# A change to a kernel

A Trainium2 kernel in raw Bass. Each change is traced through the code before it is run; then its result is given, and at the end why.

## The inputs

From the reference program:

~~~python
D_MODEL = 1024
BATCH = 1
SEQ = 256
DEPTH = 2
CHUNK = 64
MEM_LEN = 256
Q_BLOCK = 128
N_MIXERS = 2
DA_HEADS = 6
DA_HEAD_DIM = 64
DA_WIDTH = DA_HEADS * 2 * DA_HEAD_DIM
HG_HEADS = 6
HG_KEY_DIM = 128
HG_VAL_DIM = 128
HG_KEY_WIDTH = HG_HEADS * HG_KEY_DIM
HG_VAL_WIDTH = HG_HEADS * HG_VAL_DIM
MEM_HEADS = 4
MEM_HEAD_DIM = 64
MEM_WIDTH = MEM_HEADS * MEM_HEAD_DIM
MIX_WIDTH = DA_WIDTH + MEM_WIDTH
D_FF_DENSE = 2816
N_EXPERTS = 8
TOP_K = 2
D_FF_EXPERT = 3584
EPS = 1e-6
MASK_VALUE = -1e30
N_A = (DEPTH + 1) // 2
N_B = DEPTH // 2
F32 = jnp.float32
DEPTH_2 = 1
D_MIX = D_MODEL
GLA_HEADS = 4
GLA_DV = (D_MIX // 2) // GLA_HEADS
GLA_DK = GLA_DV // 2
GLA_GATE_RANK = 16
GLA_TAU = 16.0
GLA_CHUNK = 64
MOBA_HEADS = 8
MOBA_HD = (D_MIX - GLA_HEADS * GLA_DV) // MOBA_HEADS
MOBA_BLOCK = 256
MOBA_TOPK = 3
MOBA_QCHUNK = 8
REL_BUCKETS = 32
REL_MAX_DIST = 128
D_FF = 4 * D_MODEL
N_ADA = 6
GLA_QK_W = GLA_HEADS * GLA_DK
GLA_V_W = GLA_HEADS * GLA_DV
D_IN = sum(IN_WIDTHS)
def setup_inputs(seed=0):
    out = dict(first_inputs(seed))
    for name, value in second_inputs(seed + 1).items():
        if name != "x":
            out[name + "_2"] = value
    return out
def setup_inputs(seed=0):
    import zlib
    import numpy as np
    out = dict(_drawn_inputs(seed))
    spreads = {}
    factors = {'a_lam_k1': 3.059,
     'a_lam_q2': 3.217,
     'a_subln': 6.119,
     'a_mem_norm': 8.0,
     'b_norm_mix': 4.196,
     'b_out_norm': 8.0,
     'b_mem_norm': 8.0,
     'dense_norm': 4.298,
     'b_gla_gate_2': 3.188,
     'g_gla_out_2': 3.45,
     'moe_norm': 8.0}
    for name, (base, spread) in spreads.items():
        noise = np.random.default_rng([zlib.crc32(name.encode()), seed]).standard_normal(out[name].shape)
        drawn = base * np.exp(spread * noise) if base else spread * noise
        out[name] = __import__('jax').numpy.asarray(drawn.astype(out[name].dtype))
    for name, factor in factors.items():
        out[name] = (out[name] * factor).astype(out[name].dtype)
    return out
~~~

## The kernel

This version passes the check below. Parts that the changes do not touch are left out, as marked.

~~~python
from contextlib import ExitStack
import numpy as np
import concourse.bass as bass
from concourse import mybir
F32 = mybir.dt.float32
F32R = mybir.dt.float32r
BF16 = mybir.dt.bfloat16
I32 = mybir.dt.int32
U32 = mybir.dt.uint32
ALU = mybir.AluOpType
ACT = mybir.ActivationFunctionType
AX = mybir.AxisListType
P = 128
SEQ = 256
TILES = SEQ // P
D = 1024
KC = D // P
# ... lines 18 to 27 left out
EXPERTS = 8
# ... lines 29 to 46 left out
UNIT = 2048
# ... lines 48 to 52 left out
EXPERT_STEPS = FF_EXPERT // EHID
# ... lines 54 to 56 left out
C_IDENT, C_LATER, C_IOTA, C_TREE = 0, P, 2 * P, 3 * P
# ... lines 58 to 60 left out
C_ALL = C_BEFORE + EXPERTS * EXPERTS
# ... lines 62 to 78 left out
        at = (TILES - 1 - tile) * SEQ
# ... lines 80 to 109 left out
def program(nc, A, consts, buckets, out, semaphores, numbers, known, stages, capacity):
    ctx = ExitStack()
    def sb(name, shape, dt=F32, stack=ctx):
        return stack.enter_context(nc.sbuf_tensor(name, shape, dt))
    def semaphore(name):
# ... lines 115 to 117 left out
    def at(*label):
        if known is None:
            return semaphore("prep_dry"), 1
        name, n = known[label]
        return semaphore(name), n
    with ctx:
# ... lines 124 to 128 left out
        over = ExitStack()
        plain = sb("plain", [P, 2, KC * SEQ], F32, over)
# ... lines 131 to 133 left out
        con = sb("con", [P, C_ALL])
        mix = sb("mix", [P, TILES, D])
# ... lines 136 to 146 left out
        headsq = sb("headsq", [P, TILES * HG_HEADS])
        neg_lam = sb("neg_lam", [P, 4])
# ... lines 149 to 155 stand in the diff
        even2 = sb("even2", [P, 8])
        even = sb("even", [P, 32])
        ident = con[:, C_IDENT:C_IDENT + P]
        over = ExitStack()
# ... lines 160 to 169 left out
        slot_hi = sb("slot_hi", [P, 2, KC, P], F32R, over)
# ... lines 171 to 173 left out
        e_gated = sb("e_gated", [P, EHID], F32, over)
        slot_lo = sb("slot_lo", [P, 2, KC, P], F32R, over)
# ... lines 176 to 182 stand in the diff
        pairs_eq = sb("pairs_eq", [P, TILES, 64], F32, over)
        rank = sb("rank", [P, TILES, EXPERTS], F32, over)
# ... lines 185 to 189 left out
        token_row = sb("token_row", [P, EXPERTS], U32, over)
# ... lines 191 to 205 left out
        bank = [ctx.enter_context(nc.psum_tensor(f"bank{i}", [P, 512], F32)) for i in range(8)]
# ... lines 207 to 210 left out
        G = {}
# ... lines 212 to 231 left out
        ring = Ring("")
        more_ring = Ring("more_", G["experts"], RING)
        block_out = semaphore("block_out")
        dense_half = semaphore("dense_half")
        gain_in = [semaphore("gain_in0"), semaphore("gain_in1")]
        loaded = {n: semaphore(f"in_{n}") for n in
# ... lines 238 to 241 left out
        y_cleared = semaphore("y_cleared")
# ... lines 243 to 251 left out
        def scale_col(name, t):
# ... lines 253 to 258 stand in the diff
        block = ctx.enter_context(nc.Block())
        def wide(ap):
            return ap.rearrange("l (k p) n -> p (l k) n", p=P)
        W = {"kv_a": wide(A["a_w_mem_kv"]), "kv_b": wide(A["b_w_mem_kv"]), "a_in": wide(A["a_w_in"]),
# ... lines 263 to 280 left out
        def rel_places():
            return work[0:BUCKETS + 1, 0:8], work[0:BUCKETS + 1, 8:520], work[0:8, 520:1032]
# ... lines 283 to 423 left out
        pick = taken_a
        h_again = rows[:, :, :]
        def y_place(e, again):
            return y_dram.rearrange("(e two p) d -> p e two d", two=2, p=P)[:, bass.ds(e, 1), again, :].rearrange("p e d -> p (e d)")
# ... lines 428 to 436 left out
        class ExpertLoop(Loop):
            def __init__(self, name):
# ... lines 439 to 441 left out
                self.listed = semaphore(f"{name}_tokens_listed")
                self.rows_in = [semaphore(f"{name}_rows_in{i}") for i in range(2)]
                self.rows_turned = semaphore(f"{name}_rows_turned")
                self.slots_hi = semaphore(f"{name}_slots_hi")
                self.slots_lo = semaphore(f"{name}_slots_lo")
# ... lines 447 to 506 left out
        def _(sp):
            def load(R, g, rounds, src, split):
# ... lines 509 to 513 left out
                for n in range(2):
# ... lines 515 to 519 left out
                    sp.dma_start(d, c).then_inc(R.landed[g % RING], 16)
            def half(n):
# ... lines 522 to 529 left out
                return u.rearrange("p (k n) -> p k n", k=2)
            sp.dma_start(mix[:, :, :], A["mem"][0].rearrange("(t p) d -> p t d", p=P)).then_inc(loaded["mem"], 16)
# ... lines 532 to 540 stand in the diff
                        load_block(name, j)
            if have("dense"):
# ... lines 543 to 555 left out
            if have("experts"):
                def experts(R):
# ... lines 558 to 601 left out
        def _(pool):
# ... lines 603 to 626 left out
            relx, onehot, relout = rel_places()
            pool.memset(relx, 1.0).then_inc(S("relx"), 1)
            pool.wait_ge(*S.last())
            pool.dma_start(relx[0:BUCKETS, :], A["rel_bias_2"]).then_inc(loaded["rel"], 16)
            pool.dma_start(onehot, buckets).then_inc(loaded["rel"], 16)
            lam4 = lam_place()
            for n, name in enumerate(("a_lam_q1", "a_lam_q2", "a_lam_k1", "a_lam_k2")):
                pool.dma_start(lam4[:, n, :], A[name][0].partition_broadcast(P)).then_inc(loaded["lam"], 16)
            pool.dma_start(lb[:, 0, :], A["b_lb_logits"].rearrange("l (h p) -> p (l h)", p=P),
                           allow_slow_non_contiguous=True).then_inc(loaded["lb"], 16)
            pool.dma_start(b_gate[:, :], A["b_gla_gate_2"].rearrange("l (g p) -> p (l g)", p=P),
# ... lines 638 to 643 stand in the diff
            if have("diff"):
                load_gain()
            if have("experts"):
                pool.memset(y_zero[:, :], 0.0).then_inc(S("y zero"), 1)
# ... lines 648 to 655 stand in the diff
                load_gain()
# ... lines 657 to 664 stand in the diff
                load_gain()
                load_gain()
# ... lines 667 to 673 stand in the diff
                                            bass.IndirectOffsetOnAxis(ap=token_row[:, e:e + 1], axis=0))\
                        .then_inc(L.rows_in[e % 2], 16)
                def store(e):
                    pool.wait_ge(L.y_out, e + 2)
                    pool.dma_start(y_place(e, 0), y_rows[:, e % 2, :]).then_inc(L.y_stored, 16)
                    pool.wait_ge(L.y_stored, 16 * (e + 1))
                    pool.sem_inc(L.y_free, 1)
# ... lines 681 to 687 stand in the diff
                    if e + 3 < EXPERTS:
                        gather(e + 3)
                    store(e)
                pool.wait_ge(*at("route", "y_row"))
                pool.wait_ge(*at("experts run"))
# ... lines 693 to 697 left out
            if have("ada"):
                pool.wait_ge(*at("experts done"))
                for n in range(1, N_ADA // 2):
                    load_ada(pool, ada[:, 2 * n - 2:2 * n, :], n)
                pool.dma_start(w_gate[:, :], A["w_gla_gate_2"][0]).then_inc(loaded["wgate"], 16)
# ... lines 703 to 726 left out
        def flat(ap):
            return ap.rearrange("p a b -> p (a b)")
        NORM_BLOCKS = [(kc, t) for kc in range(KC) for t in range(TILES)]
        @block.scalar
        def _(act):
            S = Signals("scalar", semaphore, numbers)
            S.stage("prep")
            def split_hi(R, g, rounds, n=UNIT):
                u = g - R.first
                act.wait_ge(R.landed[g % RING], 32 * (u // RING + 1) + 32 * rounds)
                before = u - SPLIT + 1 + R.credit
                if before > 0:
                    act.wait_ge(R.hi_used, before + RING * rounds)
                    act.wait_ge(R.lo, before + RING * rounds)
                act.activation(w_hi[:, g % SPLIT, 0:n], raw[:, g % RING, 0:n], ACT.Copy).then_inc(R.hi, 1)
# ... lines 742 to 747 left out
            def squares(name, src, junk, ready):
                act.wait_ge(*ready)
                n = NORMS.index(name)
                act.activation(junk, src[:, 0, :], ACT.Square, accum_out=squares_of[:, n, 0:1]).then_inc(S(name, "squares"), 1)
# ... lines 752 to 781 left out
            def leave(name, j, dst, normed=None):
# ... lines 783 to 786 left out
                for t in range(TILES):
                    out_ = act.activation(dst[:, t, c:c + n], bank[2 * ((B[name] + j) % 3) + t][:, 0:n], ACT.Copy,
                                          scale=1.0 if normed is None else scale_col(normed, t))
                out_.then_inc(block_out, 1)
            def product(name, dst, meanwhile=None, behind=None, normed=None):
                for j, (c, n) in enumerate(COLS[name]):
                    for h in range(2 if j else 0):
                        split_hi(ring, G[name] + 2 * j + h, 0, 4 * n)
                    if j > 0 and dst is not None:
                        leave(name, j - 1, dst, normed)
                        if behind is not None:
                            behind(j - 1)
                if meanwhile is not None:
                    meanwhile()
                if dst is not None:
                    leave(name, len(COLS[name]) - 1, dst, normed)
# ... lines 803 to 866 left out
            def decayed_out(d):
# ... lines 868 to 875 left out
                for n, (t, h0, m) in enumerate(out_pieces(d)):
                    c = act.activation(mix[:, t, h0 * P:(h0 + m) * P], bank[n][:, 0:m * P], ACT.Copy)
# ... lines 878 to 883 stand in the diff
                           .then_inc(L.gated, 1)
# ... lines 885 to 904 left out
            def prepare():
                act.wait_ge(*at("lam sums"))
# ... lines 907 to 914 stand in the diff
                S.stage("memory")
                load_sqrt()
                act.wait_ge(loaded["first column"], 16)
# ... lines 918 to 924 left out
                act.wait_ge(loaded["columns"], 16 * (len(GAIN_COLS) - 1))
# ... lines 926 to 934 left out
                split_hi(ring, G["kv_b"] + 1, 0)
                squares("x", x, proj[:, 0, D:2 * D], (loaded["x"], 16))
                deviation("x")
# ... lines 938 to 943 stand in the diff
                split_hi(ring, G["a_in"] + 1, 0)
# ... lines 945 to 966 left out
            if have("dense"):
# ... lines 968 to 970 left out
                split_hi(ring, G["dense"], 0)
                load_sqrt()
                split_hi(ring, G["dense"] + 1, 0)
                squares("dense", x, mix[:, 0, :], at("a_out", "added", 1))
# ... lines 975 to 981 stand in the diff
            if have("b_in"):
# ... lines 983 to 991 left out
                def leave_b(j):
                    c, n = COLS["b_in"][j]
                    act.wait_ge(ring.used, G["b_in"] + 2 * j + 2)
                    if j == 0:
                        act.wait_ge(*at("b", "scale"))
# ... lines 997 to 1033 left out
            if have("b_out"):
                S.stage("b_out")
                turn_split("mix_b", G["b_out"])
                product("b_out", None)
# ... lines 1038 to 1049 stand in the diff
                act.activation(ratio[:, 1, :], ratio[:, 0, :], ACT.Exp).then_inc(S("route", "exp"), 1)
            if have("experts"):
                S.stage("experts")
                def experts(R, L, again):
# ... lines 1054 to 1059 left out
                    def hidden_hi(p, n):
                        act.wait_ge(L.turned, n)
                        act.activation(flat(e_hid_hi[:, :, :]), bank[2 * p][:, :], ACT.Copy).then_inc(L.hid_hi, 1)
                    def slots(buffer, n):
                        act.wait_ge(L.rows_turned, n)
                        for k in range(2):
                            c = act.activation(flat(slot_hi[:, buffer, 4 * k:4 * k + 4, :]), bank[6 + k][:, :], ACT.Copy)
                        c.then_inc(L.slots_hi, 1)
                    def y_leaves(buffer, g, rounds, e):
# ... lines 1069 to 1073 left out
                        if again:
                            act.wait_ge(L.y_out, e + 2)
                            act.dma_start(y_place(e, 1), y_rows[:, buffer, :]).then_inc(L.y_stored, 16)
                            act.wait_ge(L.y_stored, 16 * e + 16)
                            act.sem_inc(L.y_free, 1)
                    def first():
                        g = G["experts"]
# ... lines 1081 to 1089 stand in the diff
                        split_hi(R, FIRST_STEP, 0)
                        split_hi(R, FIRST_STEP + 1, 0)
                    def pair(d, last):
                        r = PAIR_STEPS * d
                        for j in range(PAIR_STEPS):
                            g, n = FIRST_STEP + RING * j, PAIR_STEPS * d + j + 1
                            p, half, step = j % 2, j // EXPERT_STEPS, j % EXPERT_STEPS
# ... lines 1097 to 1196 left out
        def _(dve):
            S = Signals("vector", semaphore, numbers)
            S.stage("prep")
            def f32(ap):
                return ap.bitcast(F32)
            def split_lo(R, g, rounds, n=UNIT):
                u = g - R.first
                dve.wait_ge(R.hi, u + 1 + R.credit + RING * rounds)
                before = u - SPLIT + 1 + R.credit
                if before > 0:
                    dve.wait_ge(R.used, before + RING * rounds)
                dve.tensor_tensor(w_lo[:, g % SPLIT, 0:n], raw[:, g % RING, 0:n], f32(w_hi[:, g % SPLIT, 0:n]),
                                  ALU.subtract).then_inc(R.lo, 1)
# ... lines 1210 to 1242 left out
            def squares(name, src, junk, ready):
                n = NORMS.index(name)
                dve.wait_ge(*ready)
                dve.tensor_tensor_reduce(junk, src[:, 1, :], src[:, 1, :], 1.0, 0.0, ALU.mult, ALU.add, squares_of[:, n, 1:2])\
                   .then_inc(S(name, "squares, second tile"), 1)
# ... lines 1248 to 1253 left out
            def inverse(name):
                n = NORMS.index(name)
                dve.wait_ge(*at(name, "deviation"))
                dve.reciprocal(scale_of[:, n, :], scale_of[:, n, :]).then_inc(S(name, "scale"), 1)
# ... lines 1258 to 1269 left out
            def biases(heads):
                for i in heads:
                    slope = 2.0 ** (-8.0 * (i + 1) / DA_HEADS)
                    o = dve.scalar_tensor_tensor(out=diff_bias(i), in0=con[:, C_DIST:C_DIST + SEEN], scalar=-slope,
                                                 in1=con[:, C_MASK:C_MASK + SEEN], op0=ALU.mult, op1=ALU.add)
                o.then_inc(S("diff biases", heads[-1]), 1)
# ... lines 1276 to 1323 left out
            def product(name, added, gate=None, behind=None, ahead=0):
                def add(j):
                    c, n = COLS[name][j]
                    dve.wait_ge(ring.used, G[name] + 2 * j + 2)
                    for t in range(TILES):
                        y = bank[2 * ((B[name] + j) % 3) + t][:, 0:n]
                        if gate is not None:
                            dve.tensor_tensor(mix[:, t, c:c + n], y, gate[:, c:c + n], ALU.mult).then_inc(S(), 1)
                            dve.wait_ge(*S.last())
                            y = mix[:, t, c:c + n]
                        o = dve.tensor_tensor(x[:, t, c:c + n], x[:, t, c:c + n], y, ALU.add)
                    o.then_inc(block_out, 1)
                    numbers[(name, "added", j)] = ("block_out", B[name] + j + 1)
                for j, (c, n) in enumerate(COLS[name]):
                    for h in range(0 if j >= ahead else 2, 2):
                        split_lo(ring, G[name] + 2 * j + h, 0, 4 * n)
                        if added and j > 0 and h == 0:
                            add(j - 1)
                    if behind is not None:
                        behind(j)
                if added:
                    add(len(COLS[name]) - 1)
# ... lines 1346 to 1450 left out
            def keep(d, level):
# ... lines 1452 to 1460 left out
                else:
                    half, n = P // 2, 1 << (level - 1)
# ... lines 1463 to 1478 left out
            def decays(d, level):
                n = 1 << (level - 1)
                before, after = (z.rearrange("p g (b two n) -> p (g b) two n", two=2, n=n) for z in (d.before, d.after))
# ... lines 1482 to 1497 left out
            def ada_sum(count):
                for n in range(ada_done[0], min(ada_done[0] + count, ADA_ROWS if have("ada") else 0)):
                    a, k = n // KC, n % KC
                    acc, c = work[:, a * D:(a + 1) * D], c_col[:, k:k + 1]
                    if n == 0:
                        dve.wait_ge(*at("ada", "c"))
                    dve.wait_ge(ada_in[n % ADA_BUFFERS], 16 * (n // ADA_BUFFERS + 1))
                    if k == 0:
                        dve.tensor_scalar(acc, ada_row(n), c, None, ALU.mult).then_inc(ada_ready, 1)
                    else:
                        dve.wait_ge(ada_ready, n)
                        dve.scalar_tensor_tensor(out=acc, in0=ada_row(n), scalar=c, in1=acc, op0=ALU.mult, op1=ALU.add)\
                           .then_inc(ada_ready, 1)
                    ada_done[0] = n + 1
            def mlp_round(R, L, g, rounds, step, nt, n):
# ... lines 1513 to 1515 left out
                        dve.scalar_tensor_tensor(out=hid[:, p, t, :], in0=bank[2 * p + t][:, HID:2 * HID], scalar=scale_col("dense", t),
                                                 in1=gated[:, p, t, :], op0=ALU.mult, op1=ALU.mult).then_inc(L.hidden, 1)
                def hidden_lo(p):
                    for t in range(nt):
                        dve.wait_ge(L.hid_hi, nt * (step + p) + t + 1)
                        dve.tensor_tensor(hid_lo[:, p, :, t * P:(t + 1) * P],
                                          bank[2 * p + t][:, 0:HID].rearrange("p (k s) -> p k s", k=2),
                                          f32(hid_hi[:, p, :, t * P:(t + 1) * P]), ALU.subtract).then_inc(L.hid_lo, 1)
                if n == 2:
                    split_lo(R, g, rounds)
# ... lines 1526 to 1532 stand in the diff
                    split_lo(R, g + 3, rounds)
                hidden_lo(0)
                if n == 2:
                    ada_sum(2)
                    split_lo(R, g + 4, rounds)
                    hidden(1)
                    split_lo(R, g + 5, rounds)
                    hidden_lo(1)
                    ada_sum(3)
# ... lines 1542 to 1581 left out
            if have("a_in"):
# ... lines 1583 to 1588 left out
                dve.wait_ge(loaded["lb"], 16)
                dve.tensor_tensor(lb[:, 1, :], lb[:, 0, :], lb[:, 0, :], ALU.subtract).then_inc(S("lb shifted"), 1)
                dve.wait_ge(*at("lam exp"))
                dve.tensor_tensor(neg_lam[:, 2:3], neg_lam[:, 1:2], neg_lam[:, 0:1], ALU.subtract).then_inc(S(), 1)
# ... lines 1593 to 1598 left out
                dve.wait_ge(*S.last())
                dve.tensor_tensor(lb[:, 2, :], lb[:, 1, :], lb[:, 1, :], ALU.subtract).then_inc(S(), 1)
# ... lines 1601 to 1610 stand in the diff
                dve.wait_ge(*at("diff biases", 5))
                maxima(a_items[0], diff_bias(0))
# ... lines 1613 to 1638 left out
            if have("a_out"):
# ... lines 1640 to 1647 left out
                product("a_out", True, behind=early_dense)
            if have("dense"):
                S.stage("dense")
                squares("dense", x, mix[:, 1, :], at("a_out", "added", 1))
# ... lines 1652 to 1659 stand in the diff
                for n in range(2):
                    c = slice(n * 512, (n + 1) * 512)
# ... lines 1662 to 1664 left out
                    o.then_inc(S("dense", "added", n), 1)
            if have("b_in"):
# ... lines 1667 to 1680 left out
                def inside(j):
                    if j == 0:
                        decayed_start(hgrn)
                    if j == 2:
                        for c in (0, 1, 4):
                            dve.wait_ge(*at("b_turn", "taken", c))
                            h0 = B_TURNS[c][3]
                            for h in range(h0, h0 + 2):
                                low, high = lb[:, 2, h:h + 1], lb[:, 3, h:h + 1]
# ... lines 1690 to 1756 left out
                head_scale("hgrn", 1, lambda h, t: t * HG_HEADS + h)
            if have("b_out"):
# ... lines 1759 to 1778 stand in the diff
                    l = logits[:, t, :]
                    other = l.unsqueeze(1).broadcast_to([P, EXPERTS, EXPERTS])
                    own = l.unsqueeze(2).broadcast_to([P, EXPERTS, EXPERTS])
# ... lines 1782 to 1787 left out
                dve.tensor_tensor(ratio[:, 0, :], best[:, :, 1], best[:, :, 0], ALU.subtract).then_inc(S("route", "gap"), 1)
# ... lines 1789 to 1796 left out
                dve.tensor_scalar(chosen[:, :, :], rank[:, :, :], 1.5, None, ALU.is_lt).then_inc(S("route", "chosen"), 1)
# ... lines 1798 to 1801 left out
                    h = dve.scalar_tensor_tensor(out=mix[:, t, :], in0=x[:, t, :], scalar=scale_col("moe", t), in1=g,
                                                 op0=ALU.mult, op1=ALU.mult)
# ... lines 1804 to 1817 left out
            def route_rest():
# ... lines 1819 to 1823 left out
                number = con[:, C_IOTA:C_IOTA + EXPERTS].unsqueeze(1).broadcast_to([P, TILES, EXPERTS])
# ... lines 1825 to 1845 left out
                dve.tensor_copy(y_row[:, :], flat(row_f[:, :, :])).then_inc(S("route", "y_row"), 1)
# ... lines 1847 to 1851 left out
                dve.tensor_tensor(ratio[:, 3, :], ratio[:, 1, :], ratio[:, 2, :], ALU.mult).then_inc(S("route", "shares"), 1)
            if have("experts"):
                S.stage("experts")
                def experts(R, L, again):
# ... lines 1856 to 1862 left out
                    def slots(buffer, n):
                        dve.wait_ge(L.slots_hi, n)
                        for k in range(2):
                            o = dve.tensor_tensor(flat(slot_lo[:, buffer, 4 * k:4 * k + 4, :]), bank[6 + k][:, :],
                                                  f32(flat(slot_hi[:, buffer, 4 * k:4 * k + 4, :])), ALU.subtract)
                        o.then_inc(L.slots_lo, 1)
                    iota = con[:, C_IOTA:C_IOTA + P]
                    def pick_tokens(e):
                        for t in range(TILES):
                            o = dve.tensor_scalar(pick[:, t, 0:P], iota, place[:, again, t, bass.ds(e, 1)], None, ALU.is_equal)
                        o.then_inc(L.picked, 1)
                    def first():
                        g = G["experts"]
                        pick_tokens(0)
                        if again:
                            split_lo(R, g, 0)
                            split_lo(R, g + 1, 0)
                            slots(0, 1)
                            split_lo(R, g + 2, 0)
# ... lines 1882 to 1901 stand in the diff
                    def pair(d, last):
                        r = PAIR_STEPS * d
                        for j in range(PAIR_STEPS):
                            g, n = FIRST_STEP + RING * j, PAIR_STEPS * d + j + 1
                            p, half, step = j % 2, j // EXPERT_STEPS, j % EXPERT_STEPS
# ... lines 1907 to 1932 left out
                scale = ada_first[:, 1, :]
# ... lines 1934 to 1942 left out
                    dve.tensor_tensor(mix[:, t, :], x[:, t, :], g, ALU.mult).then_inc(S("gained", t), 1)
# ... lines 1944 to 2031 left out
        def _(pe):
# ... lines 2033 to 2069 left out
            def turn_pair(tag, src, n, b):
                for i, (k, t) in enumerate(NORM_BLOCKS[4 * n:4 * n + 4]):
                    mm = pe.transpose(bank[b][:, i * P:(i + 1) * P], src[:, t, k * P:(k + 1) * P], ident)
                mm.then_inc(S(tag, "turned", n), 1)
            def run_idle(count, b):
                for _ in range(count):
                    pe.matmul(bank[b][:, :], zero[:, :], con[:, 0:SEQ].bitcast(BF16), start=True, stop=True, skip_group_check=True)
# ... lines 2077 to 2115 left out
            def product(name, tag, behind=None, inner=None, after=None):
                for j, (c, n) in enumerate(COLS[name]):
                    b = B[name] + j
                    if j > 0 and behind is not None:
                        behind(j - 1)
                    if b >= 3:
                        pe.wait_ge(block_out, b - 2)
                    for h in range(2):
                        if j == 0:
                            pe.wait_ge(*at(tag, "taken", 2 * h + 1))
                        consume(ring, G[name] + 2 * j + h, 0,
                                [(bank[2 * (b % 3) + t][:, 0:n], columns_terms(h, t, n), h == 0, h == 1) for t in range(TILES)],
                                inner=inner if j == 0 and h == 0 else None)
                        if after is not None:
                            after(j, h)
# ... lines 2131 to 2223 left out
            def seed(banks):
                for b in banks:
                    pe.matmul(bank[b][:, :], zero[:, :], con[:, 0:SEQ].bitcast(BF16), start=True, stop=False,
                              skip_group_check=True)
# ... lines 2228 to 2263 left out
            if have("memory"):
                S.stage("memory")
                pe.wait_ge(loaded["ident"], 16)
                pe.wait_ge(loaded["mem"], 16)
# ... lines 2268 to 2270 left out
                for _ in range(24):
                    pe.matmul(bank[0][:, 0:P], zero[:, :], zero[:, :], start=True, stop=True, skip_group_check=True)
                product("kv_a", "norm_kv_a")
                def turn_x(n0):
                    pe.wait_ge(loaded["x"], 16)
# ... lines 2276 to 2289 stand in the diff
                    early_turns("a_turn", "a_in", A_TURNS, j)
# ... lines 2291 to 2401 left out
            if have("b_out"):
                S.stage("b_out")
                turn_split("mix_b", mix, at("hgrn", "normed", 0), 14, 1,
                           later={1: at("hgrn", "normed", 1), 2: at("hgrn", "normed", 2), 3: at("mix_b")})
# ... lines 2406 to 2424 stand in the diff
                pe.wait_ge(loaded["con"], 16)
                pe.wait_ge(*at("zero"))
                later = con[:, C_LATER:C_LATER + P]
# ... lines 2428 to 2431 left out
                mm.then_inc(S("route", "order"), 1)
            if have("experts"):
                S.stage("experts")
                def experts(R, L, again):
# ... lines 2436 to 2445 left out
                    def down(h, n, g, rounds, first, last):
                        pe.wait_ge(L.hid_lo, n)
                        consume(R, g + h, rounds,
# ... lines 2449 to 2459 stand in the diff
                        pe.wait_ge(h_back, 16)
                        pe.wait_ge(L.picked, n)
                        for k in range(KC):
# ... lines 2463 to 2465 left out
                        mm.then_inc(L.rows_turned, 1)
                    def turn_rows(buffer, rows_in, n):
                        pe.wait_ge(L.rows_in[buffer], rows_in)
                        if n is not None:
                            pe.wait_ge(L.slots_lo, n)
                        for k in range(KC):
                            mm = pe.transpose(bank[6 + k // 4][:, k % 4 * P:(k % 4 + 1) * P],
                                              rows[:, buffer, k * P:(k + 1) * P], ident)
                        mm.then_inc(L.rows_turned, 1)
                    def first():
                        g = G["experts"]
# ... lines 2477 to 2492 stand in the diff
                            g, n = FIRST_STEP + RING * j, PAIR_STEPS * d + j + 1
                            p, half, step = j % 2, j // EXPERT_STEPS, j % EXPERT_STEPS
# ... lines 2495 to 2500 left out
                            if step == EXPERT_STEPS - 1:
                                pe.wait_ge(L.slots_hi, 2 * d + half + 2)
                                pe.wait_ge(L.slots_lo, 2 * d + half + 2)
# ... lines 2504 to 2507 left out
                            if step == 3 and not (last and half == 1):
                                if again:
# ... lines 2510 to 2516 stand in the diff
                                if step == 0 and h == 0:
                                    pe.wait_ge(L.y_out, 2 * d + half + 1)
# ... lines 2519 to 2605 left out
def build(nc, shapes, known=None, stages=STAGES, capacity=CAPACITY):
    A = {n: nc.dram_tensor(f"in_{n}", s, F32, kind="ExternalInput").ap() for n, s in shapes.items()}
# ... lines 2608 to 2624 left out
~~~

## The check

Each version is built for the chip and then run in the instruction-level simulator with its race detector on. The run must end, and the outputs must be finite and agree with the reference within bounds. A version can fail by a data race, a semaphore race, a deadlock, NaN or inf, wrong values, a read of memory that it has not written, or a refusal by the build. The simulator fills memory that was never written with NaN and refuses most reads of bytes that still belong to an earlier tile.

## Change 1, to the kernel above

~~~diff
--- before.py
+++ after.py
@@ -149,7 +149,8 @@
         lb = sb("lb", [P, 4, HG_HEADS])
         b_gate = sb("b_gate", [P, 2])
         flag = sb("flag", [P, 2], I32)
-        y_zero = sb("y_zero", [P, 512])
+        w_router = sb("w_router", [P, KC, EXPERTS])
+        y_zero = sb("y_zero", [P, 256])
         gain_col = sb("gain_col", [P, len(GAIN_COLS), KC])
         squares_of = sb("squares_of", [P, len(NORMS), TILES])
         scale_of = sb("scale_of", [P, len(NORMS), TILES])
@@ -176,7 +177,6 @@
         rows = sb("rows", [P, 2, D], F32, over)
         y_rows = sb("y_rows", [P, 2, D], F32, over)
         taken_a = sb("taken_a", [P, TILES, D], F32, over)
-        w_router = sb("w_router", [P, KC, EXPERTS], F32, over)
         logits = sb("logits", [P, TILES, EXPERTS], F32, over)
         best = sb("best", [P, TILES, 8], F32, over)
         pairs_gt = sb("pairs_gt", [P, TILES, 64], F32, over)
@@ -253,6 +253,8 @@
             return scale_of[:, NORMS.index(name), t:t + 1]
         def moe_xT(k):
             return plain[:, 0, k * SEQ:(k + 1) * SEQ]
+        def logits_rows():
+            return plain[0:EXPERTS, 1, 0:SEQ]
         def gain_at(name, k):
             n = GAIN_COLS.index(name)
             return gain_col[:, n, k:k + 1]
@@ -532,9 +534,9 @@
             sp.dma_start(con[:, 0:P], consts[:, 0:P]).then_inc(loaded["ident"], 16)
             if have("memory"):
                 load_block("kv_a", 0)
-            sp.dma_start(x[:, :, :], A["x"][0].rearrange("(t p) d -> p t d", p=P)).then_inc(loaded["x"], 16)
             if have("memory"):
                 load_block("kv_b", 0)
+            sp.dma_start(x[:, :, :], A["x"][0].rearrange("(t p) d -> p t d", p=P)).then_inc(loaded["x"], 16)
             for name in ("a_in", "a_out"):
                 if have(name):
                     for j in range(len(COLS[name])):
@@ -638,6 +640,8 @@
                            allow_slow_non_contiguous=True).then_inc(loaded["bgate"], 16)
             pool.dma_start(c_col[:, :], A["c_2"].rearrange("b (k p) -> p (b k)", p=P),
                            allow_slow_non_contiguous=True).then_inc(loaded["c"], 16)
+            pool.dma_start(w_router[:, :, :], A["moe_router"].rearrange("l (k p) e -> p (l k) e", p=P)).then_inc(loaded["router"], 16)
+            pool.wait_ge(block_out, 1)
             pool.dma_start(con[:, P:C_ALL], consts[:, P:C_ALL]).then_inc(loaded["con"], 16)
             pool.wait_ge(*at("rel rows"))
             pool.dma_start(rel_rows, relout).then_inc(rel_stored, 16)
@@ -648,8 +652,8 @@
                 pool.wait_ge(*S.last())
                 pool.wait_ge(block_out, B["a_in"] + 5)
                 for e in range(EXPERTS):
-                    pool.dma_start(y_place(e, 1).rearrange("p (a d) -> p a d", a=2),
-                                   y_zero[:, :].unsqueeze(1).broadcast_to([P, 2, 512])).then_inc(y_cleared, 16)
+                    pool.dma_start(y_place(e, 1).rearrange("p (a d) -> p a d", a=4),
+                                   y_zero[:, :].unsqueeze(1).broadcast_to([P, 4, 256])).then_inc(y_cleared, 16)
             if have("hgrn"):
                 if have("ada"):
                     ada_rows(pool)
@@ -657,8 +661,6 @@
                 tree_keys(pool, S, "hgrn")
             if have("route"):
                 load_gain()
-                pool.wait_ge(*at("b_out", "added", 1))
-                pool.dma_start(w_router[:, :, :], A["moe_router"].rearrange("l (k p) e -> p (l k) e", p=P)).then_inc(loaded["router"], 16)
                 pool.wait_ge(*at("norm_moe", "h"))
                 pool.dma_start(h_dram.rearrange("(t p) d -> p t d", p=P), mix[:, :, :]).then_inc(h_stored, 16)
             if have("ada"):
@@ -667,7 +669,7 @@
             if have("experts"):
                 L = expert_loop
                 def gather(e):
-                    pool.wait_ge(L.listed, 1 if e == 0 else 2)
+                    pool.wait_ge(L.listed, 1)
                     if e >= 2:
                         pool.wait_ge(L.rows_turned, e - 1)
                     pool.indirect_dma_start(rows[:, e % 2, :], None, h_dram,
@@ -681,7 +683,7 @@
                 pool.wait_ge(h_stored, 16)
                 pool.wait_ge(y_cleared, 16 * EXPERTS)
                 pool.sem_inc(L.y_free, 2)
-                for e in range(3):
+                for e in range(1, 3):
                     gather(e)
                 load_ada(pool, ada_first[:, :, :], 0)
                 for e in range(EXPERTS):
@@ -878,6 +880,8 @@
                 c.then_inc(S(d.tag, "out"), 1)
             def mlp_round(R, L, g, rounds, step, nt, n):
                 def silu(p):
+                    if n == 1:
+                        act.wait_ge(*at("dense", "scale"))
                     act.wait_ge(R.used, g - R.first + R.credit + 2 * p + 2 + RING * rounds)
                     for t in range(nt):
                         act.activation(gated[:, p, t, :], bank[2 * p + t][:, 0:HID], ACT.Silu, scale=scale_col("dense", t))\
@@ -907,8 +911,6 @@
                 act.activation(neg_lam[:, 0:2], neg_lam[:, 0:2], ACT.Exp).then_inc(S("lam exp"), 1)
                 act.wait_ge(*at("lb shifted"))
                 act.activation(lb[:, 1, :], lb[:, 1, :], ACT.Exp).then_inc(S("lb exp"), 1)
-                act.wait_ge(*at("rel product"))
-                act.activation(rel_places()[2], bank[0][0:8, :], ACT.Copy).then_inc(S("rel rows"), 1)
                 act.wait_ge(loaded["c"], 16)
                 act.activation(c_col[:, :], c_col[:, :], ACT.Silu).then_inc(S("ada", "c"), 1)
             if have("memory"):
@@ -938,6 +940,8 @@
                 for n in range(2):
                     gain_hi("norm_a", "x", n, "a_norm_mix", 4 + n)
                 split_hi(ring, G["a_in"], 0)
+                act.wait_ge(*at("rel product"))
+                act.activation(rel_places()[2], bank[0][0:8, :], ACT.Copy).then_inc(S("rel rows"), 1)
                 leave("kv_b", 0, kv[:, 1], "mem")
                 for n in range(2, 4):
                     gain_hi("norm_a", "x", n, "a_norm_mix", 4 + n)
@@ -975,7 +979,6 @@
                 for n in range(2, 4):
                     gain_hi("norm_dense", "dense", n, "dense_norm", 4 + n)
                 deviation("dense")
-                act.wait_ge(*at("dense", "scale"))
                 mlp_round(ring, dense_loop, G["dense"], 0, 0, TILES, 1)
                 repeat(act, DENSE_STEPS // 2,
                        lambda i: mlp_round(ring, dense_loop, G["dense"] + 3, i, 2 * i + 1, TILES, 2))
@@ -1038,12 +1041,17 @@
             if have("route"):
                 S.stage("route")
                 load_sqrt()
-                for n in range(3):
+                def gained(n):
                     act.wait_ge(*at("moe", "turned", n))
                     for k in range(2 * n, 2 * n + 2):
                         c = act.activation(moe_xT(k), bank[6 + n % 2][:, k % 2 * SEQ:(k % 2 + 1) * SEQ], ACT.Copy,
                                            scale=gain_at("moe_norm", k))
                     c.then_inc(S("norm_moe", "copied", n), 1)
+                gained(0)
+                gained(1)
+                for h in range(2):
+                    split_hi(ring, G["experts"] + h, 0)
+                gained(2)
                 squares("moe", x, mix[:, 0, :], at("b_out", "added", 1))
                 deviation("moe")
                 act.wait_ge(*at("route", "gap"))
@@ -1081,9 +1089,15 @@
                         act.sem_inc(L.y_out, 1)
                         if again:
                             act.sem_inc(L.y_free, 2)
-                        split_hi(R, g, 0)
-                        split_hi(R, g + 1, 0)
-                        slots(0, 1)
+                        if again:
+                            split_hi(R, g, 0)
+                            split_hi(R, g + 1, 0)
+                            slots(0, 1)
+                        else:
+                            act.wait_ge(*at("experts", "first rows"))
+                            act.activation(flat(slot_hi[:, 0, 0:4, :]), bank[6][:, :], ACT.Copy).then_inc(S("experts", "first slots"), 1)
+                            act.wait_ge(L.rows_turned, 1)
+                            act.activation(flat(slot_hi[:, 0, 4:8, :]), bank[7][:, :], ACT.Copy).then_inc(L.slots_hi, 1)
                         split_hi(R, g + 2, 0)
                         split_hi(R, g + 3, 0)
                         silu(0, g + 3, 0, 1)
@@ -1526,7 +1540,7 @@
                 ada_sum(2)
                 if n == 2:
                     split_lo(R, g + 1, rounds)
-                ada_sum(2)
+                    ada_sum(2)
                 split_lo(R, g + 2, rounds)
                 hidden(0)
                 if n == 2:
@@ -1601,10 +1615,10 @@
                 dve.wait_ge(*S.last())
                 dve.tensor_scalar(lb[:, 3, :], lb[:, 2, :], -1.0, 1.0, ALU.mult, ALU.add).then_inc(S(), 1)
                 def behind(j):
-                    if j == 1:
+                    if j == 2:
                         dve.wait_ge(loaded["con"], 16)
-                    if j in (1, 2):
-                        biases(range(3 * j - 3, 3 * j))
+                    if j in (2, 3):
+                        biases(range(3 * j - 6, 3 * j - 3))
                 product("a_in", False, behind=behind, ahead=1)
             if have("diff"):
                 S.stage("diff")
@@ -1652,8 +1666,8 @@
                 variance("dense")
                 for n in range(2, 4):
                     gain_lo("norm_dense", n, "dense_norm", 4 + n)
+                inverse("dense")
                 split_lo(ring, G["dense"] + 1, 0)
-                inverse("dense")
                 mlp_round(ring, dense_loop, G["dense"], 0, 0, TILES, 1)
                 for i in range(DENSE_STEPS // 2):
                     mlp_round(ring, dense_loop, G["dense"] + 3, i, 2 * i + 1, TILES, 2)
@@ -1759,20 +1773,22 @@
                 S.also("mix_b")
                 S.stage("b_out")
                 turn_split("mix_b")
-                product("b_out", True)
+                product("b_out", True, behind=lambda j: split_lo(ring, G["experts"], 0) if j == 1 else None)
             if have("route"):
                 S.stage("route")
+                squares("moe", x, mix[:, 1, :], at("b_out", "added", 1))
                 dve.wait_ge(*at("moe", "turned", 3))
                 for k in range(6, 8):
                     o = dve.tensor_scalar(moe_xT(k), bank[7][:, k % 2 * SEQ:(k % 2 + 1) * SEQ], gain_at("moe_norm", k), None, ALU.mult)
                 o.then_inc(S("norm_moe", "copied", 3), 1)
-                squares("moe", x, mix[:, 1, :], at("b_out", "added", 1))
                 variance("moe")
                 inverse("moe")
                 dve.wait_ge(*at("moe", "scale"))
+                dve.wait_ge(*at("route", "rows"))
+                dve.tensor_copy(logits_rows(), bank[0][0:EXPERTS, 0:SEQ]).then_inc(S("route", "rows out"), 1)
                 dve.wait_ge(*at("route", "logits"))
                 for t in range(TILES):
-                    o = dve.tensor_scalar(logits[:, t, :], bank[2 * t][:, 0:EXPERTS], scale_col("moe", t), None, ALU.mult)
+                    o = dve.tensor_scalar(logits[:, t, :], bank[1][:, t * EXPERTS:(t + 1) * EXPERTS], scale_col("moe", t), None, ALU.mult)
                 o.then_inc(S(), 1)
                 dve.wait_ge(*S.last())
                 for t in range(TILES):
@@ -1882,20 +1898,22 @@
                             split_lo(R, g + 3, 0)
                             hidden(0, 1)
                             return
-                        dve.wait_ge(L.named, 1)
-                        dve.tensor_copy(token_row[:, 0:1], bank[2][:, 0:1]).then_inc(L.listed, 1)
                         for t in range(TILES):
                             o = dve.tensor_tensor(pick[:, t, P:EXPERTS * P].rearrange("p (e s) -> p e s", e=EXPERTS - 1),
                                                   iota.unsqueeze(1).broadcast_to([P, EXPERTS - 1, P]),
                                                   place[:, 0, t, 1:EXPERTS].unsqueeze(2).broadcast_to([P, EXPERTS - 1, P]),
                                                   ALU.is_equal)
                         o.then_inc(L.picked, 1)
-                        split_lo(R, g, 0)
                         split_lo(R, g + 1, 0)
-                        slots(0, 1)
-                        dve.wait_ge(L.named, 2)
+                        dve.wait_ge(*at("experts", "first slots"))
+                        dve.tensor_tensor(flat(slot_lo[:, 0, 0:4, :]), bank[6][:, :], f32(flat(slot_hi[:, 0, 0:4, :])), ALU.subtract)\
+                           .then_inc(S("experts", "first slots, low"), 1)
+                        dve.wait_ge(L.slots_hi, 1)
+                        dve.tensor_tensor(flat(slot_lo[:, 0, 4:8, :]), bank[7][:, :], f32(flat(slot_hi[:, 0, 4:8, :])), ALU.subtract)\
+                           .then_inc(L.slots_lo, 1)
+                        split_lo(R, g + 2, 0)
+                        dve.wait_ge(L.named, 1)
                         dve.tensor_copy(token_row[:, 1:EXPERTS], bank[3][:, 1:EXPERTS]).then_inc(L.listed, 1)
-                        split_lo(R, g + 2, 0)
                         split_lo(R, g + 3, 0)
                         hidden(0, 1)
                         route_rest()
@@ -2276,14 +2294,17 @@
                     for n in range(n0, n0 + 2):
                         pe.wait_ge(*at("norm_kv_b", "taken", n))
                         turn_pair("x", x, n, 4 + n)
-                product("kv_b", "norm_kv_b", after=lambda j, h: turn_x(0) if h == 0 else None)
+                def behind_b(j, h):
+                    if h == 0:
+                        turn_x(0)
+                        relx, onehot, _ = rel_places()
+                        pe.wait_ge(loaded["rel"], 32)
+                        pe.wait_ge(*at("relx"))
+                        pe.wait_ge(block_out, 1)
+                        pe.matmul(bank[0][0:8, :], relx, onehot, start=True, stop=True).then_inc(S("rel product"), 1)
+                product("kv_b", "norm_kv_b", after=behind_b)
             if have("a_in"):
                 S.stage("a_in")
-                relx, onehot, _ = rel_places()
-                pe.wait_ge(loaded["rel"], 32)
-                pe.wait_ge(*at("relx"))
-                pe.wait_ge(block_out, 1)
-                pe.matmul(bank[0][0:8, :], relx, onehot, start=True, stop=True).then_inc(S("rel product"), 1)
                 def behind(j):
                     if j == 0:
                         pe.wait_ge(*at("rel rows"))
@@ -2406,19 +2427,24 @@
                 product("b_out", "mix_b", after=early_x("b_out", "moe"))
             if have("route"):
                 S.stage("route")
-                pe.wait_ge(loaded["router"], 16)
-                for n in range(2, 4):
-                    if n == 2:
-                        pe.wait_ge(*at("b_out", "added", 1))
-                    pe.wait_ge(*at("norm_moe", "copied", n - 2))
-                    turn_pair("moe", x, n, 4 + n)
-                for k0 in (0, 4):
+                def route_products(k0):
                     for n in range(k0 // 2, k0 // 2 + 2):
                         pe.wait_ge(*at("norm_moe", "copied", n))
-                    for t in range(TILES):
-                        for k in range(k0, k0 + 4):
-                            mm = pe.matmul(bank[2 * t][:, 0:EXPERTS], moe_xT(k)[:, t * P:(t + 1) * P], w_router[:, k, :],
-                                           start=(k == 0), stop=(k == KC - 1), skip_group_check=True)
+                    for k in range(k0, k0 + 4):
+                        mm = pe.matmul(bank[0][0:EXPERTS, 0:SEQ], w_router[:, k, :], moe_xT(k), start=(k == 0), stop=(k == KC - 1),
+                                       skip_group_check=True)
+                    if k0 > 0:
+                        mm.then_inc(S("route", "rows"), 1)
+                pe.wait_ge(loaded["router"], 16)
+                route_products(0)
+                pe.wait_ge(*at("b_out", "added", 1))
+                for n in range(2, 4):
+                    turn_pair("moe", x, n, 4 + n)
+                route_products(4)
+                pe.wait_ge(*at("route", "rows out"))
+                for t in range(TILES):
+                    mm = pe.transpose(bank[1][:, t * EXPERTS:(t + 1) * EXPERTS], logits_rows()[:, t * P:(t + 1) * P],
+                                      con[0:EXPERTS, C_IDENT:C_IDENT + EXPERTS])
                 mm.then_inc(S("route", "logits"), 1)
                 run_idle(9, 3)
                 pe.wait_ge(*at("route", "chosen"))
@@ -2449,11 +2475,11 @@
                                 [(bank[4 + c][:, :], [(e_hid_hi[:, 2 * h + k, :], e_hid_lo[:, 2 * h + k, :], k * D + c * 512, 512)
                                                       for k in range(2)], first and h == 0, last and h == 1) for c in range(2)])
                     def name_tokens(first, end):
-                        pe.wait_ge(L.picked, 1 if first == 0 else 2)
+                        pe.wait_ge(L.picked, 2)
                         for e in range(first, end):
                             for t in range(TILES):
                                 number = con[:, C_DIST + (TILES - 1 - t) * SEQ:C_DIST + (TILES - 1 - t) * SEQ + 1]
-                                mm = pe.matmul(bank[2 if e == 0 else 3][:, e:e + 1], pick[:, t, e * P:(e + 1) * P], number,
+                                mm = pe.matmul(bank[3][:, e:e + 1], pick[:, t, e * P:(e + 1) * P], number,
                                                start=(t == 0), stop=(t == 1))
                         mm.then_inc(L.named, 1)
                     def gather_rows(n):
@@ -2477,16 +2503,26 @@
                         if again:
                             gather_rows(1)
                         else:
-                            name_tokens(0, 1)
-                            run_idle(8, 4)
-                            name_tokens(1, EXPERTS)
-                            turn_rows(0, 16, None)
-                        pe.wait_ge(L.slots_hi, 1)
-                        pe.wait_ge(L.slots_lo, 1)
+                            run_idle(3, 4)
+                            pe.wait_ge(*at("norm_moe", "h"))
+                            pe.wait_ge(L.picked, 1)
+                            for k in range(KC):
+                                for t in range(TILES):
+                                    mm = pe.matmul(bank[6 + k // 4][:, k % 4 * P:(k % 4 + 1) * P], mix[:, t, k * P:(k + 1) * P],
+                                                   pick[:, t, 0:P], start=(t == 0), stop=(t == 1))
+                                if k == 3:
+                                    mm.then_inc(S("experts", "first rows"), 1)
+                            mm.then_inc(L.rows_turned, 1)
+                            pe.wait_ge(*at("experts", "first slots, low"))
                         for h in range(4):
+                            if h == (0 if again else 2):
+                                pe.wait_ge(L.slots_hi, 1)
+                                pe.wait_ge(L.slots_lo, 1)
                             up(0, 0, h, g, 0)
+                            if not again and h == 1:
+                                name_tokens(1, EXPERTS)
                         if not again:
-                            pe.wait_ge(L.listed, 2)
+                            pe.wait_ge(L.listed, 1)
                     def pair(d, last):
                         r = PAIR_STEPS * d
                         for j in range(PAIR_STEPS):
@@ -2510,7 +2546,7 @@
                                     pe.wait_ge(L.slots_lo, 2 * d + half + 1)
                                     gather_rows(2 * d + half + 2)
                                 else:
-                                    turn_rows(1 - half, 16 * d + 16 * (half + 1), 2 * d + half + 1)
+                                    turn_rows(1 - half, 16 * d + 16, 2 * d + half + 1)
                             for h in (2, 3):
                                 up(1 - p, buffer, h, g, r)
                             for h in range(2):
~~~

### Trace

1. Hunks in order.
- `w_router` leaves the `over` stack; `y_zero` shrinks from 512 to 256 columns.
- `logits_rows()` names `plain[0:8, 1, 0:256]`.
- The SP load of `x` moves behind `kv_b`.
- Pool loads the router early and waits `block_out` 1 before `con`.
- The clear of y uses four pieces of 256.
- `gather(0)` goes; `listed` counts to 1.
- `silu` takes the "dense scale" wait.
- "rel rows" moves from `prepare` into the memory stage on scalar; "rel product" moves into `kv_b` on PE, bank 0.
- Scalar splits expert units 0 and 1 in route; the first slots come in two halves, banks 6 and 7.
- One `ada_sum(2)` becomes conditional.
- Biases move to j = 2, 3.
- `inverse("dense")` moves up.
- `behind` splits expert unit 0 low inside `b_out`.
- Router products are transposed: bank 0, then bank 1.
- Expert 0 is gathered by matmul from `mix`; the `rows_in` values change.

2. Space and shapes. `w_router` is 8·8·4 = 256 bytes per partition and `y_zero` gives back 1024, so the permanent part shrinks by 768 and the overlay by 256. Each y row of 1024 is 4 × 256, matching the broadcast. The router now has its own bytes, so its early DMA overwrites nothing; PE still waits `loaded["router"]` 16.

3. Does pool's wait on `block_out` 1 close a cycle? The first increment is scalar's `leave` of `kv_a`. Rel, lam, lb, bgate, c and router DMAs are issued before the wait. The first printed vector user of `con` waits in a_in at j = 2. PE's memory stage prints waits on `ident` and `mem`, and none on `con`. Early users in left-out lines cannot be checked. No printed wait closes a cycle.

4. Rel product. `kv_a` is b = 0 (banks 0, 1), `kv_b` b = 1 (banks 2, 3), and `turn_x(0)` uses 4, 5. The matmul into bank 0 waits `block_out` 1, so `kv_a` has left. Scalar copies bank 0 after "rel product". In a_in, b = 3 returns to bank 0, and `behind(0)` waits "rel rows". Scalar reaches the copy after `gain_hi` 0, 1, which need only `turn_x(0)`, issued ahead of the matmul. No cycle.

5. Biases. j = 2 gives heads 0..2 and j = 3 gives 3..5, so the label ("diff biases", 5) still exists. `block_out, B["a_in"] + 5` shows five a_in blocks, so j = 3 occurs.

6. Dense scale. In round n = 1 `silu(0)` waits for the scale. Vector runs `gain_lo` 2, 3, then `inverse`, which needs the deviation; scalar issues that after `gain_hi` 2, 3 without needing unit 1's low part. `hidden` follows `gated`, hence the scale.

7. Ada rows. A round with n = 1 now sums 2 rows instead of 4; n = 2 sums 2+2+2+3 = 9. If HID is 256 there are 11 steps, so five double rounds: 45 + 2 = 47, formerly 49. Is `ADA_ROWS` 48 with no other caller? Six parts of eight chunks would make 48. `ADA_ROWS` and any later `ada_sum` call are in left-out lines; `ada_done` carries the remainder to any later call. This stays open: a missing row would leave a wait on `ada_ready` unmet.

8. The `b_out` tail. Vector at j = 1 does: unit 0 low, `add(0)`, unit 1 low, then low of expert unit 0, then `add(1)`. The expert split needs scalar's high part, issued after `gained(1)`, which needs turned 1, which needs added 0. None needs added 1. Scalar's `split_hi` of the expert units needs only the unit itself landed, earlier units consumed and low parts made. No cycle appears.

9. Bank 0 in route. `route_products(0)` now runs before PE's wait on ("b_out", "added", 1), behind the router load and copied 0 and 1. Step 8 shows `add(1)` can still be reading its banks. Those are `2 * ((B["b_out"] + 1) % 3) + t`. With kv 0, 1, a_in 2..6 and a_out 7, 8, b_in starts at 9. Seven b_in blocks put b_out at 16, 17, banks 2 to 5, and bank 0 is free. Five would put its second block at 15, banks 0 and 1, a collision. The count of b_in blocks is in a left-out line, so the printed lines do not decide it. Bank 1 is touched only after "rows out", behind added 1.

10. Router operands. lhsT `w_router[:, k, :]` is [128, 8], moving `moe_xT(k)` is [128, 256], output [8, 256] in one bank, start at k = 0 only. Vector copies it to partitions 0..7 of `plain[:, 1]`. PE waits "rows out", transposes [8, 128] with an 8 × 8 identity, and writes columns 0..7 and 8..15 of bank 1. Vector reads these columns after "logits". The copy reads PSUM on vector, which the Trainium skill's PSUM page permits.

11. Turns 2 and 3 into banks 6, 7 lost their copied waits. `route_products(0)` waits copied 0 and 1 first, so the banks are drained. The junk write of `squares` to `mix[:, 1]` comes behind b_out's products, which had already consumed the turned mix.

12. Expert 0 gather. `mix` [token, 128 features] transposed times `pick` [token, slot] gives [feature, slot], the layout a turned row had. PE waits "norm_moe h" and picked 1. Each 128-column group ends before the next starts; the start flag clears bits, not data (PSUM page), so earlier groups stay. Scalar reads bank 6 after "first rows" while PE fills bank 7: different banks. Vector reads bank 6 after "first slots" and bank 7 after `slots_hi` 1.

13. `up` for h = 0, 1 waits for the low first half (chunks 0..3), h = 2 for all. `name_tokens` runs after h = 1 in bank 3, while `up(0, …)` accumulates in p = 0's banks. It needs picked 2, issued by vector before the slots. Vector's `split_lo(g + 2)` precedes its wait on named; it needs scalar's high part of that unit and early units consumed. Then listed 1 releases PE and pool.

14. Counts. Gathers 1, 3, 5, 7 fill buffer 1; 2, 4, 6 fill buffer 0. d = 0: half 0 waits buffer 1 at 16 (expert 1), half 1 waits buffer 0 at 16 (expert 2). d = 1: 32 and 32 (experts 3, 4). d = 3, half 0: 64 (expert 7); half 1 is skipped when last. `gather(2)` waits `rows_turned` 1, `gather(3)` waits 2, freeing buffer 1.

15. Weighing. Every printed chain closes. Riskiest is bank 0 written before added 1, resting on the b_out block's bank, with the 47 ada rows second; neither is shown to fail by the printed lines. The line `route_products(4)` behind `pe.wait_ge(*at("b_out", "added", 1))` closes the later half. The forecast is a narrow pass, with a bank 0 race as the main alternative.

Verdict before the run: it passes the check (chance of passing: 58 in 100).

### Result

The version deadlocked.

~~~text
DeadlockException: Deadlock detected!
simulate(): machine quiescent with 52 timeline(s) still parked — deadlock:
  core 0 I-12126: parked on SemWait { wait: SyncWait { sync_type: semaphore, id: 145, ant_name: Some("ada_ready"), wait_mode: sem_ge_imm, wait_value: Some(48), wait_reg: None }, receive_overhead_ns: 29 }
  core 0 I-256: parked on SemWait { wait: SyncWait { sync_type: semaphore, id: 107, ant_name: Some("lo_ready"), wait_mode: sem_ge_imm, wait_value: Some(52), wait_reg: None }, receive_overhead_ns: 0 }
  core 0 I-3529: parked on SemWait { wait: SyncWait { sync_type: semaphore, id: 201, ant_name: Some("vector_b_in"), wait_mode: sem_ge_imm, wait_value: Some(8), wait_reg: None }, receive_overhead_ns: 8 }
  core 0 I-4065: parked on SemWait { wait: SyncWait { sync_type: semaphore, id: 202, ant_name: Some("tensor_b_in"), wait_mode: sem_ge_imm, wait_value: Some(1), wait_reg: None }, receive_overhead_ns: 8 }
  core 0 I-4066: parked on DeviceAcq
~~~

## Trying a fix

Step 7 found this fault: its 47 sums against 48 match the message's `ada_ready` wait for 48. The newly indented `ada_sum(2)` set it off. The repair must supply the missing sum; after the dense loop it leaves the round with n = 1 short.

~~~diff
--- before.py
+++ after.py
@@ -1672,4 +1672,5 @@
                 for i in range(DENSE_STEPS // 2):
                     mlp_round(ring, dense_loop, G["dense"] + 3, i, 2 * i + 1, TILES, 2)
+                ada_sum(2)
                 for n in range(2):
                     c = slice(n * 512, (n + 1) * 512)
~~~

The added call takes up the two rows removed from the first round, and the `min` with `ADA_ROWS` stops it at the last row. It follows the final `ada_sum(3)` directly, where the last rows were summed before. The rows in `b_out` and the new router and expert order have not yet run, so a bank 0 conflict or another hidden fault could still appear. A pass is somewhat more likely. Chance of passing: 69 in 100.

The patched version passed the check.

The run confirms that the unmet wait is gone; the patched version was not run on a chip. The patch cures the fault: the missing row is really summed. The forecast's "takes up the two rows removed" is off: from 47, the `min` admits one. The first round stays short, so nothing of the change is given up. The forecast's "directly" rests on lines 1542 to 1581, which are left out, so whether anything stands between `ada_sum(3)` and the added call is not shown. By the count, making `ada_sum(3)` an `ada_sum(4)` in the double rounds would also serve; that was not run, and the code that loads the rows is left out. Bank 0 was not tested alone.

## Why change 1 failed

The code and the message give the rule: a `sem_ge` wait needs its semaphore raised to the value it names, and here each summed row adds one. Before the change the calls offered one row more than needed, and `min(...)` cut off the excess; that margin could not cover two removed rows. A chip would hang too, since the Trainium skill's page "Debugging Trainium Hangs" lists unsatisfiable semaphore waits as a cause.

The trace in hindsight. Step 7 reached the place and the right numbers, and even named the unmet wait. It then left the matter open, and step 15 ranked it second and forecast a pass.

What was left possible is that a later `ada_sum` call might make up the difference. The printed code argued against that: `N_ADA` is 6 and `KC` is 8, and the old total exceeded their product by only one, the sign of a budget fitted to these calls. Taking two rows from a margin of one should have outweighed the rest. "If HID is 256" could also have been closed: `hidden_lo` splits `bank[2 * p + t][:, 0:HID]` into two runs of P.

Step 9's question about bank 0 before "added 1" applies to the patched version too, since the patch leaves those lines alone. That run, with the race detector on, reported no fault there, which speaks against a collision; the count of b_in blocks that would show why is in a left-out line.

To carry over. When work spread over pipeline rounds is moved or made conditional, recount its total over all trips against the number the consumer needs; if the old total was above it by less than the amount removed, treat the shortfall as the leading fault.
